# A change to a kernel

A Trainium2 kernel in raw Bass. Each change is traced through the code before it is run; then its result is given, and at the end why.

## The inputs

From the reference program:

~~~python
D_MODEL = 1024
BATCH = 1
SEQ = 1024
DEPTH = 1
CHUNK = 64
Q_BLOCK = 128
HEAD_DIM = 64
N_HEADS_FOX = 8
N_HEADS_DSA = 8
IDX_HEADS = 8
IDX_DIM = 64
TOPK_MAX = 256
ROPE_THETA = 10000.0
N_GROUPS = 4
EXPERTS_PER_GROUP = 8
N_EXPERTS = N_GROUPS * EXPERTS_PER_GROUP
TOP_K_INNER = 2
D_EXPERT = 512
EPS = 1e-6
W_FOX = N_HEADS_FOX * HEAD_DIM
W_DSA = N_HEADS_DSA * HEAD_DIM
IN_SPLITS = (W_FOX, W_FOX, W_FOX, N_HEADS_FOX,
             W_DSA, HEAD_DIM, HEAD_DIM,
             IDX_HEADS * IDX_DIM, IDX_DIM, IDX_HEADS,
             D_MODEL, D_MODEL)
IN_COLS = 3 * W_FOX + N_HEADS_FOX + W_DSA + 2 * HEAD_DIM + IDX_HEADS * IDX_DIM + IDX_DIM + IDX_HEADS + 2 * D_MODEL
POOL_WINDOWS = (2, 4, 8, 16)
POOL_GROUPS = len(POOL_WINDOWS)
POOL_WIDTH = D_MODEL // 2
POOL_GROUP_DIM = POOL_WIDTH // POOL_GROUPS
RNN_WIDTH = D_MODEL
RNN_HEADS = 16
RNN_HEAD_DIM = RNN_WIDTH // RNN_HEADS
RNN_CONV = 4
LRU_C = 8.0
D_FF = 3 * D_MODEL
FFN_CONV = 3
PLE_DIM = 256
N_BRANCH = 2
def setup_inputs(seed=0):
    out = dict(first_inputs(seed))
    for name, value in second_inputs(seed + 1).items():
        if name != "x":
            out[name + "_2"] = value
    return out
def setup_inputs(seed=0):
    import zlib
    import numpy as np
    out = dict(_drawn_inputs(seed))
    spreads = {}
    factors = {'norm1_g': 4.293,
     'b_gate': 8.0,
     'qn_fox': 8.0,
     'kn_fox': 8.0,
     'qn_dsa': 8.0,
     'kn_dsa': 8.0,
     'router_b_grp': 33.189,
     'router_b_exp': 30.842,
     'b_rg_gates_2': 21.748,
     'ffn_conv_b_2': 5.176,
     'g_ple_gate_2': 8.0,
     'g_ple_post_2': 3.818,
     'norm2_g': 3.838,
     'g_mix_pre_2': 2.877,
     'g_mix_post_2': 3.319,
     'pool_scale_2': 3.786,
     'g_ffn_post_2': 3.512}
    for name, (base, spread) in spreads.items():
        noise = np.random.default_rng([zlib.crc32(name.encode()), seed]).standard_normal(out[name].shape)
        drawn = base * np.exp(spread * noise) if base else spread * noise
        out[name] = __import__('jax').numpy.asarray(drawn.astype(out[name].dtype))
    for name, factor in factors.items():
        out[name] = (out[name] * factor).astype(out[name].dtype)
    return out
~~~

## The kernel

This version passes the check below. Parts that the changes do not touch are left out, as marked.

~~~python
from contextlib import ExitStack
import numpy as np
import concourse.bass as bass
from concourse import mybir
F32 = mybir.dt.float32
F32R = mybir.dt.float32r
BF16 = mybir.dt.bfloat16
I32 = mybir.dt.int32
ACT = mybir.ActivationFunctionType
ALU = mybir.AluOpType
AX = mybir.AxisListType
ds = bass.ds
P = 128
D = 1024
T = 1024
KD = D // P
NB = T // P
HALF = 512
# ... lines 19 to 24 left out
N_GRP, N_EXP, PER_GRP = 4, 32, 8
FE = 512
D_FF = 3072
POOL_WINDOWS = (2, 4, 8, 16)
LRU_C = 8.0
SLOTS = (2 * T + N_EXP * (P - 1)) // P
# ... lines 31 to 39 left out
class Chain:
# ... lines 41 to 49 left out
    def enter(self, i, per):
        self.off, self.start, self.per = i * per, self.n, per
    def leave(self, count):
        assert self.n - self.start == self.per, (self.n - self.start, self.per)
        self.n, self.off = self.start + self.per * count, 0
# ... lines 55 to 68 left out
        _at += _n
# ... lines 70 to 76 stand in the diff
for _name, _n in ITEMS:
    N0[_name] = _at
# ... lines 79 to 83 left out
def program(nc, A, out):
    alloc = nc.alloc_sbuf_tensor_at
    sems, suffix = {}, ""
    def S(name):
        if name not in sems:
            sems[name] = nc.alloc_semaphore(name=name + suffix)
        return sems[name]
# ... lines 91 to 100 left out
    o_bh, o_bl, o_c = o_b, o_b + 32768, o_b + 65536
# ... lines 102 to 105 left out
    Ah = alloc("Ah", [P, KD, T], F32R, offset=o_ah)
    Al = alloc("Al", [P, KD, T], F32R, offset=o_al)
    Bh = alloc("Bh", [P, KD, T], F32R, offset=o_bh)
    Bl = alloc("Bl", [P, KD, T], F32R, offset=o_bl)
    C = alloc("C", [P, KD, T], F32, offset=o_c)
    TT = alloc("TT", [P, 4, T], F32, offset=o_t)
    def small(name, shape, dt=F32):
        n = int(np.prod(shape[1:])) * (2 if dt == BF16 else 4)
        return alloc(name, shape, dt, offset=place((n + 31) // 32 * 32))
    ident = small("ident", [P, P])
# ... lines 116 to 132 left out
    def vec(name, j=0, n=1):
        return VEC[:, VCOL[name] + j:VCOL[name] + j + n]
# ... lines 135 to 166 left out
    R = lambda name, shape, off, dt=F32: alloc(name, shape, dt, offset=o_bh + 4096 + off)
# ... lines 168 to 183 left out
    rLf = R("rLf", [SLOTS + 1, P], 11296)
# ... lines 185 to 189 left out
    WTOK = small("WTOK", [P, 2, NB])
# ... lines 191 to 210 left out
    G12 = alloc("G12", [P, 2, NB, D], F32, offset=o_bl)
    RG = alloc("RG", [P, KD, T], F32, offset=o_bh)
    UP = alloc("UP", [P, 4, T], F32, offset=o_bl)
# ... lines 214 to 220 stand in the diff
    BG = alloc("BG", [P, KD, T], F32, offset=o_bl)
    PR = alloc("PR", [P, NB, 256], F32, offset=o_bl + 16384)
    pTh = alloc("pTh", [P, 2, T], F32R, offset=o_bl)
    pTl = alloc("pTl", [P, 2, T], F32R, offset=o_bl + 8192)
    assert at <= 229344, at
    acc = [nc.alloc_psum_tensor(f"acc{i}", [P, T], F32) for i in range(2)]
    XX = nc.alloc_psum_tensor("XX", [P, T], F32)
    X = [XX[:, i * HALF:(i + 1) * HALF] for i in range(2)]
    Y = nc.alloc_psum_tensor("Y", [P, T], F32)
    dram = lambda name, shape, dt=F32: nc.dram_tensor(name, shape, dt).ap()
# ... lines 231 to 236 left out
    ys = dram("ys", [2 * T, D])
# ... lines 238 to 243 left out
    w_lo, w_used = S("w_lo"), S("w_used")
    acc_free = [S("acc_free0"), S("acc_free1")]
# ... lines 246 to 250 left out
    W2 = A["w_in_2"][0].rearrange("(k p) n -> p k n", p=P)
# ... lines 252 to 258 left out
    landed = {}
# ... lines 260 to 266 left out
    block = stage.enter_context(nc.Block())
    chains = {}
    def chain(e, name):
        if name not in chains:
            chains[name] = Chain(e, S(f"{name}_step"))
        chains[name].e = e
        return chains[name]
    taken = [0, 0]
    def take(r):
        taken[r] += 1
        return taken[r] - 1 or None
    def product_run(pe, n0, n, ih, il, k=KD, k0=0):
        with pe.Fori(0, n // 2) as i:
            for r in range(2):
                product(pe, n0 + 2 * i + r, r, ih, il, k, k0, free=i + taken[r])
        taken[0] += n // 2
        taken[1] += n // 2
    def load(sp, n, r, src, k=KD, m=P, first=False, part=0):
        if not first:
            sp.wait_ge(w_lo, n - 1)
        sp.dma_start(wraw[:, r, 0:k, part:part + m], src).then_inc(w_land[r], 16)
    def load_run(sp, n0, n, src_of, k=KD):
        with sp.Fori(0, n // 2) as i:
            for r in range(2):
                load(sp, n0 + 2 * i + r, r, src_of(2 * i + r), k)
    def split(pool, n, r, land, k=KD, m=P, first=False):
        ch = chain(pool, "pool")
# ... lines 294 to 300 left out
    def split_run(pool, n0, n, k=KD):
        ch = chain(pool, "pool")
# ... lines 303 to 307 left out
    def product(pe, n, r, ih, il, k=KD, k0=0, m=P, free=None, ready=None, after=None, ahead=None):
# ... lines 309 to 324 left out
        last.then_inc(w_used, 1)
        if after is not None:
            after(k - 1)
    def ada_load(sp, dst, q, k, landed_sem):
        sp.dma_start(dst, A["ada_w"][0, k * P:(k + 1) * P, q * D:(q + 1) * D]).then_inc(landed_sem, 16)
# ... lines 330 to 341 left out
    def _(pool):
        ch = chain(pool, "pool")
# ... lines 344 to 351 left out
        ch(pool.affine_select(out=causb[:], in_=causb[:], compare_op=ALU.is_ge, fill=NEG, base=0,
# ... lines 353 to 359 stand in the diff
            sp.dma_start(xrows[:, b, :], A["x"][0, b * P:(b + 1) * P, :]).then_inc(S("x_in"), 16)
        for t, tile in enumerate(VECTORS):
            for name, n in tile:
                r0 = VCOL[name] - t * P
                if n == 1:
                    for h in range(2):
                        sp.dma_start(vrows[r0:r0 + 1, t, h * HD:(h + 1) * HD], A[name]).then_inc(S("vec_in"), 16)
# ... lines 367 to 369 left out
        sp.dma_start(fb[:], A["b_fgt"].broadcast_to([P, NH])).then_inc(S("vec_in"), 16)
        sp.dma_start(posi[:], A["positions"].broadcast_to([P, T])).then_inc(S("pos_in"), 16)
# ... lines 372 to 376 left out
        for n in range(2):
            load(sp, n, n, W1[:, :, C_IQ + n * P:C_IQ + (n + 1) * P], first=True)
        sp.wait_ge(S("xT_done"), 8)
# ... lines 380 to 390 stand in the diff
            if free is not None:
                pe.wait_ge(acc_free[m % 2], free)
            for b in range(NB):
                last = pe.transpose(acc[m % 2][:, b * P:(b + 1) * P], xrows[:, b, m * P:(m + 1) * P], ident[:])
            last.then_inc(S("xT_ps"), 1)
# ... lines 396 to 404 stand in the diff
            act.sem_inc(acc_free[m % 2], 1)
            act.sem_inc(S("xT_done"), 1)
# ... lines 407 to 417 stand in the diff
                dve.wait_ge(S(f"m_land{k}"), 16 * (q + 1))
                ada_rows(dve, ch, TT[:, 2 + q, :], adaraw[:, k, :], k)
            dve.sem_inc(S("ada_sum"), 1)
# ... lines 421 to 427 stand in the diff
        def _(act):
            ch = chain(act, "act")
# ... lines 430 to 438 left out
        def _(pe):
            if not on_pe:
                pe.wait_ge(S(tag + "_sum"), KD)
            for m in range(KD if on_pe else 1):
                if on_pe:
                    pe.wait_ge(S(tag + "_sq"), m + 1)
                add_mean(pe, tmp[:, m % 2 if on_pe else 2, :], m == 0, m == KD - 1 or not on_pe,
                         tag + ("_sum" if on_pe else "_mean"))
# ... lines 447 to 457 left out
    def add_mean(pe, squares, first, last, done):
        for h in range(2):
            ins = pe.matmul(Y[:, h * HALF:(h + 1) * HALF], meanD[:], squares[:, h * HALF:(h + 1) * HALF],
                            start=first, stop=last)
        ins.then_inc(S(done), 1)
    def root(act, tag, r, mean_done):
        ch = chain(act, "act")
        act.wait_ge(S(mean_done[0]), mean_done[1])
        ch(act.activation(r, Y[:], ACT.Ln, bias=eps[:]))
        ch(act.activation(r, r, ACT.Exp, scale=-0.5))
        act.sem_inc(S(tag + "_root"), 1)
    def newton_step(dve, ch, tag, r, t):
        dve.wait_ge(S(tag + "_root"), 1)
        ch(dve.scalar_tensor_tensor(t, r, -0.5, r, ALU.mult, ALU.mult))
        ch(dve.scalar_tensor_tensor(t, Y[:], EPS, t, ALU.add, ALU.mult))
        ch(dve.scalar_tensor_tensor(r, t, 1.5, r, ALU.add, ALU.mult))
# ... lines 474 to 517 left out
    def _(pe):
        for q in range(2):
            ada_columns(pe, TT[:, 2 + q, :], X[1][:, (1 - q) * 8:(1 - q) * 8 + 8], q + 1)
# ... lines 521 to 534 left out
    row = lambda t, j: t[:, ds(j, 1), :].rearrange("p a n -> p (a n)")
# ... lines 536 to 579 left out
    def _(pool):
        for n in range(Q0 + 12):
            split(pool, n, n % 2, landed[n], m=HD + 16 if n == 5 else P, first=n < 2)
# ... lines 583 to 653 left out
        ch = chain(act, "act")
# ... lines 655 to 777 left out
        ch = chain(dve, "dve")
# ... lines 779 to 800 left out
        z, e, l, t, fz, before = (FZ[:, k, :, :] for k in (0, 1, 2, 3, 4, 5))
# ... lines 802 to 980 left out
        ch = chain(dve, "dve")
# ... lines 982 to 1024 left out
    def _(act):
        ch = chain(act, "act")
# ... lines 1027 to 1058 left out
        for j in range(8):
            src = OF if j < 4 else OD
            act.activation(Ah[:, j, :], src[:, j % 4, :], ACT.Copy).then_inc(S("o_hi"), 1)
    @block.vector
    def _(dve):
        ch = chain(dve, "dve")
        for j in range(8):
            dve.wait_ge(S("o_hi"), 8 if j == 4 else j + 1)
            src = OF if j < 4 else OD
            ch(dve.tensor_tensor(Al[:, j, :], src[:, j % 4, :], Ah[:, j, :].bitcast(F32), ALU.subtract))
            dve.sem_inc(S("o_lo"), 1)
    @block.sync
    def _(sp):
# ... lines 1072 to 1080 left out
        sp.wait_ge(S("o_lo"), 8)
        for m in range(2):
            gate_pair(m, m)
        with sp.Fori(1, 4) as i:
            for r in range(2):
                weights(2 * i + r)
                sp.wait_ge(S("merged"), 2 * i + r - 1)
# ... lines 1088 to 1091 left out
    def _(pool):
        split_run(pool, N0["proj"], 16, k=4)
# ... lines 1094 to 1107 stand in the diff
        with dve.Fori(0, 4) as i:
            ch.enter(i, 8)
            for r in range(2):
                m = 2 * i + r
                dve.wait_ge(S(f"gate_in{r}"), i * 32 + 32)
                for g in range(2):
                    dve.wait_ge(w_used, 2 * m + N0["proj"] + g + 1)
                    ch(dve.tensor_tensor(TT[:, 2 * r + g, :], TT[:, 2 * r + g, :], acc[g][:], ALU.mult))
                    dve.sem_inc(acc_free[g], 1)
# ... lines 1117 to 1120 left out
                dve.sem_inc(S("merged"), 1)
            ch.leave(4)
        dve.wait_ge(S("x0T_in"), 16)
        for m in range(KD):
            dve.wait_ge(w_used, N0["wout"] + m + 1)
            ch(dve.scalar_tensor_tensor(C[:, m, :], acc[m % 2][:], MOD[:, 16 + m:17 + m], C[:, m, :],
                                        ALU.mult, ALU.add))
            dve.sem_inc(acc_free[m % 2], 1)
            dve.sem_inc(S("x1_done"), 1)
    @block.scalar
    def _(act):
        ch = chain(act, "act")
        with act.Fori(0, 4) as i:
            for r in range(2):
                m = 2 * i + r
                act.wait_ge(S("merge_sum"), m + 1)
                act.activation(row(Bh, m), TT[:, 2 * r, :], ACT.Copy).then_inc(S("merge_hi"), 1)
    @block.sync
    def _(sp):
# ... lines 1140 to 1142 left out
        sp.wait_ge(w_used, N0["wout"] + 8)
        sp.dma_start(rw[:, :, 0:N_GRP], A["router_w_grp"][0].rearrange("(k p) n -> p k n", p=P)).then_inc(S("rt_in"), 16)
        sp.dma_start(rw[:, :, N_GRP:], A["router_w_exp"][0].rearrange("(k p) n -> p k n", p=P)).then_inc(S("rt_in"), 16)
        sp.dma_start(rbias[:, 0:N_GRP], A["router_b_grp"].broadcast_to([P, N_GRP])).then_inc(S("rt_in"), 16)
        sp.dma_start(rbias[:, N_GRP:], A["router_b_exp"].broadcast_to([P, N_EXP])).then_inc(S("rt_in"), 16)
        sp.dma_start(rI[:], A["from_end"].broadcast_to([P, N_EXP])).then_inc(S("rt_in"), 16)
        sp.dma_start(rTk[:], A["result_row"]).then_inc(S("rt_in"), 16)
    def squares_after_merge(act, m):
        if m == 0:
            act.wait_ge(S("merged"), 8)
# ... lines 1153 to 1155 left out
    def _(dve):
        ch = chain(dve, "dve")
        dve.wait_ge(S("rt_in"), 16 * 6)
        ch(dve.tensor_copy(rwh[:], rw[:]))
        ch(dve.tensor_tensor(rwl[:], rw[:], rwh[:].bitcast(F32), ALU.subtract))
        dve.sem_inc(S("rt_split"), 1)
# ... lines 1162 to 1165 left out
    def _(sp):
        sp.dma_start(rZ[:], A["no_row"].broadcast_to([SLOTS + 1, P])).then_inc(S("none_in"), 16)
# ... lines 1168 to 1174 left out
    @block.gpsimd
# ... lines 1176 to 1182 stand in the diff
                                        rTk[:, k, b:b + 1], None).then_inc(S("scattered"), 16)
    @block.tensor
    def _(pe):
# ... lines 1186 to 1199 left out
        for b in range(NB):
            pe.wait_ge(acc_free[b % 2], take(b % 2))
# ... lines 1202 to 1205 left out
        for b in range(NB + 1):
            o = Y[:, HALF + b * N_EXP:HALF + (b + 1) * N_EXP]
            if b < NB:
# ... lines 1209 to 1217 stand in the diff
        act.wait_ge(S("logits"), 1)
        ch(act.activation(rLT[:], Y[0:LOGITS, :], ACT.Copy))
        act.sem_inc(S("logits"), 1)
        for b in range(NB):
            act.wait_ge(S("h2_turned"), b + 1)
            ch(act.activation(hrow[:, b, :], acc[b % 2][:], ACT.Copy))
            act.sem_inc(acc_free[b % 2], 1)
# ... lines 1225 to 1230 left out
    def _(dve):
        ch = chain(dve, "dve")
# ... lines 1233 to 1261 left out
        ch(dve.tensor_reduce(gw, grp, AX.X, ALU.add))
        ch(dve.tensor_scalar(norm, p2, 1.0, None, ALU.add))
# ... lines 1264 to 1270 stand in the diff
        for j in range(T // P):
            ch(dve.scalar_tensor_tensor(taken_by, number, float(j * P), taken_by, ALU.is_gt, ALU.add))
        ch(dve.tensor_tensor_scan(after, taken_by, taken_by, 0.0, ALU.add, ALU.bypass))
# ... lines 1274 to 1280 left out
        for k, o in enumerate((rO1, rO2)):
# ... lines 1282 to 1310 stand in the diff
    @block.sync
    def _(sp):
# ... lines 1313 to 1322 left out
        for q in range(5, UPS):
# ... lines 1324 to 1330 stand in the diff
            e = expert(s + 1)
# ... lines 1332 to 1346 left out
        sp.dma_start(RG[:], tiles(x1T)).then_inc(S("x1T_in"), 16)
# ... lines 1348 to 1472 left out
        slot(end, last=True)
        result(end)
        act.wait_ge(S("ys_free"), n + 1)
        act.sem_inc(S("experts_done"), 1)
    @block.vector
    def _(dve):
# ... lines 1479 to 1502 left out
        def slot(s, first=False, last=False):
# ... lines 1504 to 1517 left out
            dve.tensor_tensor(HTl[:], Y[:, 0:HALF].rearrange("p (m n) -> p m n", m=4), HTh[:].bitcast(F32),
                              ALU.subtract).then_inc(S("h_lo"), 1)
        end = last_slot(dve)
        slot(0, first=True)
        with dve.Fori(1, end) as s:
# ... lines 1523 to 1530 stand in the diff
    stage = ExitStack()
# ... lines 1532 to 1542 stand in the diff
        for m in range(KD):
            sp.wait_ge(S("x2_done"), m + 1)
            sp.dma_start(x2T[m * P:(m + 1) * P, :], C[:, m, :]).then_inc(S("x2T_st"), 16)
        sp.dma_start(pfix[:].rearrange("p g n -> p (g n)"), A["pool_fix"].broadcast_to([P, 64])).then_inc(S("fix_in"), 16)
        sp.wait_ge(S("bd_zero"), 1)
        for g in range(2):
            for h in range(2):
                sp.dma_start(bdr[h * HD:(h + 1) * HD, g, :, h * HD:(h + 1) * HD],
                             A["w_rg_gates_2"][0, g].rearrange("(j h) i o -> h i j o", h=2)[h])\
# ... lines 1552 to 1558 stand in the diff
        for j in range(4):
            split(pool, N0["pool"] + j, j % 2, landed[N0["pool"] + j])
            if j == 1:
# ... lines 1562 to 1569 stand in the diff
            if m >= 2:
                pe.wait_ge(S("x2_done"), m - 1)
            for b in range(NB):
                last = pe.transpose(turn_banks[m % 2][:, b * P:(b + 1) * P], G12[:, 0, b, m * P:(m + 1) * P], ident[:])
            last.then_inc(S("y_turned"), 1)
# ... lines 1575 to 1587 stand in the diff
        act.preload_act_table_set(LN_EXP)
# ... lines 1589 to 1607 stand in the diff
                dve.wait_ge(S("y_turned"), m + 1)
                ch(dve.scalar_tensor_tensor(C[:, m, :], turn_banks[m % 2][:], MOD[:, 40 + m:41 + m], RG[:, m, :],
                                            ALU.mult, ALU.add))
# ... lines 1611 to 1621 stand in the diff
            pe.wait_ge(S("xc_lo"), j + 1)
            pe.wait_ge(S("bd_split"), j + 1)
            pe.wait_ge(S("ri"), j + 1)
            for g in range(2):
                for h in range(2):
# ... lines 1627 to 1629 left out
                    pe.matmul(o, bdh[:, g, :], Bh[:, 1, cols], start=False, stop=False)
                    last = pe.matmul(o, bdl[:, g, :], Bh[:, 0, cols], start=False, stop=True)
            last.then_inc(S("rg_ps"), 1)
# ... lines 1633 to 1647 stand in the diff
        act.sem_inc(S("lru_ln"), 1)
        for r in range(2):
            act.sem_inc(S(f"gates2_st{r}"), 16)
        act.sem_inc(S("ri"), 1)
        def gate_tile(j, r):
            act.wait_ge(S("gate_raw"), 2 * j + r + 1)
            ch(act.activation(TT[:, 2 + r, :], TT[:, 2 + r, :], ACT.Sigmoid))
            act.dma_start(gates2[ds(j * 2 * P + r * P, P), :], TT[:, 2 + r, :]).then_inc(S(f"gates2_st{r}"), 16)
# ... lines 1656 to 1677 left out
            act.sem_inc(S("mult"), 1)
# ... lines 1679 to 1686 left out
        for j in range(KD):
            act.wait_ge(S("rg_raw"), j + 1)
            ch(act.activation(TT[:, j % 2, :], TT[:, j % 2, :], ACT.Gelu_apprx_tanh))
# ... lines 1690 to 1697 stand in the diff
        lam = vec("lru_lambda_2", 0, 8)
# ... lines 1699 to 1726 stand in the diff
        ch(dve.tensor_scalar(z, z, 1e-30, None, ALU.max))
# ... lines 1728 to 1735 left out
        def low(j):
# ... lines 1737 to 1741 left out
            ch(dve.tensor_tensor(Bh[:, 1, :], row(C, j), Bh[:, 0, :].bitcast(F32), ALU.subtract))
            dve.sem_inc(S("xc_lo"), 1)
# ... lines 1744 to 1750 stand in the diff
            gate_raw(j, 0)
# ... lines 1752 to 1769 left out
        with dve.Fori(0, 7) as j:
            ch.enter(j, 11)
# ... lines 1772 to 1807 stand in the diff
        def gate_pair(m, r):
            for g in range(2):
# ... lines 1810 to 1816 stand in the diff
            gate_pair(m, m)
        with sp.Fori(1, 4) as i:
            for r in range(2):
                weights(2 * i + r)
                sp.wait_ge(S("merged"), 2 * i + r - 1)
                gate_pair(2 * i + r, r)
        load_run(sp, N0["wo"], 8, lambda m: WO[:, :, ds(m * P, P)])
        sp.wait_ge(w_used, N0["mix"] + 16)
        sp.wait_ge(S("x2T_st"), 16 * KD)
# ... lines 1826 to 1833 stand in the diff
            for r in range(2):
                split(pool, N0["mix"] + 2 * i + r, r, i * 16 + landed[N0["mix"] + r], (4, 8)[r])
            ch.leave(8)
# ... lines 1837 to 1854 stand in the diff
        with dve.Fori(0, 4) as i:
            ch.enter(i, 8)
            for r in range(2):
                m = 2 * i + r
                dve.wait_ge(S(f"gate_in{r}"), i * 32 + 32)
                for g in range(2):
                    dve.wait_ge(w_used, 2 * m + N0["mix"] + g + 1)
                    ch(dve.tensor_tensor(TT[:, 2 * r + g, :], TT[:, 2 * r + g, :], acc[g][:], ALU.mult))
                    dve.sem_inc(acc_free[g], 1)
# ... lines 1864 to 1867 left out
                dve.sem_inc(S("merged"), 1)
            ch.leave(4)
    @block.scalar
    def _(act):
        ch = chain(act, "act")
        with act.Fori(0, 4) as i:
            for r in range(2):
                m = 2 * i + r
                act.wait_ge(S("merge_sum"), m + 1)
                act.activation(row(Ah, m), TT[:, 2 * r, :], ACT.Copy).then_inc(S("merge_hi"), 1)
    def after_product(tag, n0, gain, residual_in, stored, result, *split):
        def copied(act, m):
            act.wait_ge(w_used, n0 + m + 1)
            ch = chain(act, "act")
            ch(act.activation(C[:, m, :], acc[m % 2][:], ACT.Copy))
            act.sem_inc(acc_free[m % 2], 1)
# ... lines 1884 to 1898 left out
        def _(sp):
            next_weights(sp)
            for m in range(KD):
                sp.wait_ge(S(tag + "_added"), m + 1)
                sp.dma_start(result[m * P:(m + 1) * P, :], C[:, m, :]).then_inc(S(stored), 16)
# ... lines 1904 to 1910 left out
    def _(act):
        for m in range(KD):
            act.wait_ge(S("n4_added"), m + 1)
            split_rows("n5", m, act=act, gain=gain5)
            if m >= 2:
                act.wait_ge(S("n5_sum"), m - 1)
            act.activation(TT[:, m % 2, :], C[:, m, :], ACT.Square).then_inc(S("n5_sq"), 1)
        root(act, "n5", R5, ("n5_sum", KD))
    @block.tensor
    def _(pe):
        def after(j):
            pe.wait_ge(S("n5_sq"), j + 1)
            add_mean(pe, TT[:, j % 2, :], j == 0, j == KD - 1, "n5_sum")
        product(pe, N0["ffn0"], 0, Ah, Al, free=take(0), ready=(S("n5_lo"), 0), after=after)
    CH = D_FF // D
    for c in range(CH):
        n0 = N0[f"ffn{c}"]
        @block.sync
        def _(sp):
            with sp.Fori(0 if c else 1, 8) as j:
                for r in range(2):
                    load(sp, n0 + 2 * j + r, r, WUP[:, :, ds(j * P + (c * D + r * D_FF), P)])
            load_run(sp, n0 + 16, 8, lambda m: WDN[:, c * KD:(c + 1) * KD, ds(m * P, P)])
        @block.gpsimd
        def _(pool):
            split_run(pool, n0, 24)
        @block.tensor
        def _(pe):
            if c == 0:
                product(pe, n0 + 1, 1, Ah, Al, free=take(1))
# ... lines 1941 to 1948 stand in the diff
            if c == 0:
                newton_step(dve, ch, "n5", R5, TT[:, 2, :])
            with dve.Fori(0, 4) as i:
                ch.enter(i, 14)
                for r in range(2):
                    j = 2 * i + r
                    g, u = TT[:, 2 * r, :], TT[:, 1, :]
                    dve.wait_ge(w_used, 2 * j + n0 + 1)
                    ch(dve.tensor_tensor(u, acc[0][:], R5, ALU.mult))
                    dve.sem_inc(acc_free[0], 1)
# ... lines 1959 to 1965 left out
                    dve.wait_ge(w_used, 2 * j + n0 + 2)
                    ch(dve.tensor_tensor(u, acc[1][:], R5, ALU.mult))
                    dve.sem_inc(acc_free[1], 1)
# ... lines 1969 to 1973 left out
                    dve.sem_inc(S("hid_lo"), 1)
# ... lines 1975 to 2017 left out
    def _(sp):
        sp.wait_ge(w_used, N0["ffn2"] + 24)
        sp.dma_start(RG[:], tiles(x3T)).then_inc(S("x3T_in"), 16)
        sp.dma_start(PR[:], A["p_2"][0, 0].rearrange("(b p) n -> p b n", p=P)).then_inc(S("p_in"), 16)
# ... lines 2022 to 2026 left out
    def _(pe):
        pe.wait_ge(S("p_in"), 16)
        for k in range(2):
            pe.wait_ge(acc_free[k], take(k))
            for b in range(NB):
                last = pe.transpose(acc[k][:, b * P:(b + 1) * P], PR[:, b, k * P:(k + 1) * P], ident[:])
            last.then_inc(S("p_turned"), 1)
    mean_square("n7", C, TT, lambda act, m: act.wait_ge(S("n6_added"), m + 1), on_pe=True)
    @block.scalar
    def _(act):
        for k in range(2):
            act.wait_ge(S("p_turned"), k + 1)
            act.activation(pTh[:, k, :], acc[k][:], ACT.Copy).then_inc(S("p_hi"), 1)
    @block.vector
    def _(dve):
        ch = chain(dve, "dve")
        for k in range(2):
            dve.wait_ge(S("p_hi"), k + 1)
            ch(dve.tensor_tensor(pTl[:, k, :], acc[k][:], pTh[:, k, :].bitcast(F32), ALU.subtract))
            dve.sem_inc(acc_free[k], 1)
            dve.sem_inc(S("p_lo"), 1)
# ... lines 2048 to 2050 left out
    def _(sp):
        load_run(sp, N0["plep"] + 2, 6, lambda m: WPP[:, :, ds(m * P + 2 * P, P)], k=2)
        load_run(sp, N0["pleg"], 8, lambda m: WPG[:, :, ds(m * P, P)])
        sp.wait_ge(S("n6_added"), KD)
        sp.wait_ge(S("x4T_st"), 16 * KD)
        sp.dma_start(RG[:], tiles(x4T)).then_inc(S("x4T_in"), 16)
    @block.gpsimd
    def _(pool):
        split_run(pool, N0["plep"], 8, k=2)
        split_run(pool, N0["pleg"], 8)
    @block.tensor
    def _(pe):
        pe.wait_ge(S("p_lo"), 2)
        product_run(pe, N0["plep"], 8, pTh, pTl, 2)
# ... lines 2065 to 2068 left out
        ch = chain(act, "act")
# ... lines 2070 to 2073 left out
    def _(pe):
        pe.wait_ge(S("n7_lo"), KD)
        product_run(pe, N0["pleg"], 8, Ah, Al)
# ... lines 2077 to 2091 left out
        ch = chain(dve, "dve")
# ... lines 2093 to 2101 left out
    def _(pe):
        pe.wait_ge(S("result"), 1)
        for b in range(NB):
            pe.wait_ge(acc_free[b % 2], take(b % 2))
            for m in range(KD):
                last = pe.transpose(acc[b % 2][:, m * P:(m + 1) * P], C[:, m, b * P:(b + 1) * P], ident[:])
            last.then_inc(S("out_turned"), 1)
    @block.sync
    def _(sp):
        for b in range(NB):
            sp.wait_ge(S("out_row"), b + 1)
            sp.dma_start(out[0, b * P:(b + 1) * P, :], AF[:, b, :]).then_inc(S("out_st"), 16)
        sp.wait_ge(S("out_st"), 16 * NB)
# ... lines 2115 to 2146 left out
~~~

## The check

Each version is built for the chip and then run in the instruction-level simulator with its race detector on. The run must end, and the outputs must be finite and agree with the reference within bounds. A version can fail by a data race, a semaphore race, a deadlock, NaN or inf, wrong values, a read of memory that it has not written, or a refusal by the build. The simulator fills memory that was never written with NaN and refuses most reads of bytes that still belong to an earlier tile.

## Change 1, to the kernel above

~~~diff
--- before.py
+++ after.py
@@ -70,7 +70,7 @@
 C_FQ, C_FK, C_FV, C_FL, C_DQ, C_DK, C_DV, C_IQ, C_IK, C_IW, C_G = (
     0, 512, 1024, 1536, 1544, 2056, 2120, 2184, 2696, 2760, 2768)
 ITEMS = [("iq", 4), ("keys", 1), ("dviwfl", 1), ("gates", 16), ("fv", 4), ("qkd", 12), ("proj", 16), ("wout", 8),
-         ("pool", 4), ("rx", 8), ("g2", 16), ("rg", 8), ("poolw", 4), ("mix", 16), ("wo", 8),
+         ("pool", 4), ("rx", 8), ("g2", 16), ("rg", 4), ("pw_rg", 8), ("mix", 16), ("wo", 8),
          ("ffn0", 24), ("ffn1", 24), ("ffn2", 24), ("plep", 8), ("pleg", 8)]
 N0 = {}
 _at = 0
@@ -214,7 +214,7 @@
     bdr = alloc("bdr", [P, 2, 8, P], F32, offset=o_bl + 16384)
     bdh = alloc("bdh", [P, 2, P], F32R, offset=o_bl + 24576)
     bdl = alloc("bdl", [P, 2, P], F32R, offset=o_bl + 25600)
-    R3 = alloc("R3", [P, T], F32, offset=o_bl + 28672)
+    R3 = RG[:, 7, :]
     Bl2 = alloc("Bl2", [P, 4, T], F32R, offset=o_bl + 16384)
     Cl = alloc("Cl", [P, KD, T], F32R, offset=o_c)
     AF = alloc("AF", [P, KD, T], F32, offset=o_ah)
@@ -353,7 +353,7 @@
                               pattern=[[-1, P]], channel_multiplier=1))
         ch(pool.affine_select(out=strict[:], in_=strict[:], compare_op=ALU.is_gt, fill=0.0, base=0,
                               pattern=[[1, P]], channel_multiplier=-1))
-        pool.sem_inc(S("consts"), 1)
+        pool.sem_inc(S("setup"), 1)
     @block.sync
     def _(sp):
         for b in range(NB):
@@ -380,11 +380,11 @@
         sp.dma_start(tiles(x0T), C[:]).then_inc(S("x0T_st"), 16)
     @block.tensor
     def _(pe):
-        pe.wait_ge(S("consts"), 1)
+        pe.wait_ge(S("setup"), 1)
         pe.wait_ge(S("vec_in"), 16 * N_VEC)
         for t, n in enumerate(VROWS):
             last = pe.transpose(X[0][:, t * P:t * P + n], vrows[0:n, t, :], ident[0:n, 0:n])
-        last.then_inc(S("vecT"), 1)
+        last.then_inc(S("setup"), 1)
         pe.wait_ge(S("x_in"), 16 * NB)
         for m in range(KD):
             free = take(m % 2)
@@ -396,9 +396,9 @@
     @block.scalar
     def _(act):
         ch = chain(act, "act")
-        act.wait_ge(S("vecs"), 1)
+        act.wait_ge(S("setup"), 3)
         ch(act.activation(cact[:, 0, :], vec("c", 0, 8), ACT.Sigmoid))
-        act.sem_inc(S("csig"), 1)
+        act.sem_inc(S("setup"), 1)
         for m in range(KD):
             act.wait_ge(S("xT_ps"), m + 1)
             ch(act.activation(C[:, m, :], acc[m % 2][:], ACT.Copy))
@@ -407,11 +407,11 @@
     @block.vector
     def _(dve):
         ch = chain(dve, "dve")
-        dve.wait_ge(S("vecT"), 1)
+        dve.wait_ge(S("setup"), 2)
         for t, n in enumerate(VROWS):
             ch(dve.tensor_copy(VEC[:, t * P:t * P + n], X[0][:, t * P:t * P + n]))
-        dve.sem_inc(S("vecs"), 1)
-        dve.wait_ge(S("csig"), 1)
+        dve.sem_inc(S("setup"), 1)
+        dve.wait_ge(S("setup"), 4)
         ch(dve.tensor_tensor(cact[:, 1, :], cact[:, 0, :], vec("c", 0, 8), ALU.mult))
         for q in range(2):
             for k in range(KD):
@@ -421,7 +421,6 @@
         dve.wait_ge(S("ada_cols"), 2)
         ch(dve.tensor_tensor(MOD[:, 0:16], X[1][:, 0:16], vec("ada_b", 0, 16), ALU.add))
         ch(dve.scalar_tensor_tensor(gm[:, 0, :], MOD[:, 8:16], 1.0, vec("norm1_g", 0, 8), ALU.add, ALU.mult))
-        dve.sem_inc(S("gm1"), 1)
     LN_EXP = "natural_log_exp_and_others"
     def mean_square(tag, src, tmp, wait, summed=0, on_pe=False):
         @block.scalar
@@ -1094,14 +1093,16 @@
         split_run(pool, N0["wout"], 8)
     @block.tensor
     def _(pe):
-        pe.wait_ge(S("o_lo"), 8)
-        with pe.Fori(0, 8) as m:
+        for r in range(2):
+            product(pe, N0["proj"] + r, r, Ah, Al, 4, 4 * r, free=take(r), ready=(S("o_lo"), 4 * r))
+        with pe.Fori(0, 7) as m:
             for r in range(2):
-                product(pe, 2 * m + N0["proj"] + r, r, Ah, Al, 4, 4 * r, free=m + taken[r])
-        taken[0] += 8
-        taken[1] += 8
-        pe.wait_ge(S("merged"), 8)
-        product_run(pe, N0["wout"], 8, Bh, Bl)
+                product(pe, 2 * m + N0["proj"] + 2 + r, r, Ah, Al, 4, 4 * r, free=m + taken[r])
+        taken[0] += 7
+        taken[1] += 7
+        product(pe, N0["wout"], 0, Bh, Bl, free=take(0), ready=(S("merged"), 0))
+        product(pe, N0["wout"] + 1, 1, Bh, Bl, free=take(1))
+        product_run(pe, N0["wout"] + 2, 6, Bh, Bl)
     @block.vector
     def _(dve):
         ch = chain(dve, "dve")
@@ -1176,7 +1177,7 @@
     def _(pool):
         pool.wait_ge(S("none_st"), 16)
         pool.wait_ge(S("rt_in"), 16 * 6)
-        pool.wait_ge(S("placed"), 1)
+        pool.wait_ge(S("routed"), 2)
         for k in range(2):
             for b in range(NB):
                 pool.indirect_dma_start(slotlist, bass.IndirectOffsetOnAxis(ap=POS[:, k, b:b + 1], axis=0),
@@ -1209,9 +1210,9 @@
                 last = pe.matmul(o, strict[:], rOb[:, b, :], start=True, stop=(b == 0))
             for c in range(b):
                 last = pe.matmul(o, onesb[:], rOb[:, c, :], start=(b == NB and c == 0), stop=(c == b - 1))
-        last.then_inc(S("ranks"), 1)
-        pe.wait_ge(S("list_f"), 1)
-        pe.transpose(X[0][:, 0:SLOTS + 1], rLf[:], ident[0:SLOTS + 1, 0:SLOTS + 1]).then_inc(S("list_turned"), 1)
+        last.then_inc(S("routed"), 1)
+        pe.wait_ge(S("routed"), 4)
+        pe.transpose(X[0][:, 0:SLOTS + 1], rLf[:], ident[0:SLOTS + 1, 0:SLOTS + 1]).then_inc(S("routed"), 1)
     @block.scalar
     def _(act):
         ch = chain(act, "act")
@@ -1264,7 +1265,7 @@
         ch(dve.tensor_tensor(norm, norm, gw, ALU.mult))
         ch(dve.reciprocal(WTOK[:, 0, :], norm))
         ch(dve.tensor_tensor(WTOK[:, 1, :], WTOK[:, 0, :], p2, ALU.mult))
-        dve.wait_ge(S("ranks"), 1)
+        dve.wait_ge(S("routed"), 1)
         number, taken_by, after, before = (rNt[:, k, :] for k in range(4))
         ch(dve.tensor_copy(number, Y[:, HALF + NB * N_EXP:HALF + (NB + 1) * N_EXP]))
         ch(dve.memset(taken_by, 0.0))
@@ -1282,29 +1283,29 @@
             ch(dve.tensor_tensor(rT[:], o[:], rK[:], ALU.mult))
             ch(dve.tensor_reduce(top, rT[:], AX.X, ALU.add))
             ch(dve.tensor_copy(POS[:, k, :], top))
-        dve.sem_inc(S("placed"), 1)
+        dve.sem_inc(S("routed"), 1)
         for s in range(SLOTS + 1):
             ch(dve.tensor_scalar(number, after, float(s), None, ALU.is_le, ALU.add, accum_out=rSi[:, s:s + 1]))
         ch(dve.tensor_scalar(rSi[:], rSi[:], float(N_EXP - 1), None, ALU.min))
         ch(dve.tensor_copy(SLOTE[:], rSi[:]))
-        dve.sem_inc(S("slots"), 1)
+        dve.sem_inc(S("routed"), 1)
         dve.wait_ge(S("list_in"), 16)
         ch(dve.tensor_copy(rLf[:], rLi[:]))
-        dve.sem_inc(S("list_f"), 1)
-        dve.wait_ge(S("list_turned"), 1)
+        dve.sem_inc(S("routed"), 1)
+        dve.wait_ge(S("routed"), 5)
         ch(dve.tensor_copy(DST[:], X[0][:, 0:SLOTS + 1]))
         ch(dve.tensor_scalar(rSi[:], X[0][:, 0:SLOTS + 1], 0.5, -0.25, ALU.mult, ALU.add))
         ch(dve.tensor_scalar(rSi[:], rSi[:], ROUND, None, ALU.add))
         ch(dve.tensor_scalar(rSi[:], rSi[:], ROUND, None, ALU.subtract))
         ch(dve.tensor_copy(IDX[:], rSi[:]))
         ch(dve.memset(Xs[:], 0.0))
-        dve.sem_inc(S("idx_in"), 1)
+        dve.sem_inc(S("routed"), 1)
     EW1 = A["exp_w1"].rearrange("l e (k p) n -> (l e k) p n", p=P)
     EW3 = A["exp_w3"].rearrange("l e (k p) n -> (l e k) p n", p=P)
     EW2 = A["exp_w2"].rearrange("l e (k p) n -> (l e k) p n", p=P)
     piece = lambda t, i: t[ds(i, 1)].rearrange("a p n -> p (a n)")
     def slot_count(e):
-        e.wait_ge(S("slots"), 1)
+        e.wait_ge(S("routed"), 1)
         return e.value_load(NSL[0:1, 0:1], min_val=2 * T // P, max_val=SLOTS)
     def last_slot(e):
         return e.value_load(NSL[0:1, 1:2], min_val=2 * T // P - 1, max_val=SLOTS - 1)
@@ -1324,7 +1325,7 @@
             up_piece(e, q)
         for q in range(UPS, PIECES):
             down_piece(e, q)
-        sp.wait_ge(S("idx_in"), 1)
+        sp.wait_ge(S("routed"), 6)
         for q in range(5):
             up_piece(e, q)
         def up_after(s):
@@ -1523,8 +1524,25 @@
             slot(s)
         slot(end, last=True)
         place(end)
+    def sum_rows(dve, b):
+        ch = chain(dve, "dve")
+        dve.wait_ge(S(f"y_in{b}"), 16)
+        ch(dve.tensor_scalar(G12[:, 0, b, :], G12[:, 0, b, :], WTOK[:, 0, b:b + 1], None, ALU.mult))
+        ch(dve.scalar_tensor_tensor(G12[:, 0, b, :], G12[:, 1, b, :], WTOK[:, 1, b:b + 1], G12[:, 0, b, :],
+                                    ALU.mult, ALU.add))
+        dve.sem_inc(S("y_sum"), 1)
+    @block.sync
+    def _(sp):
+        sp.wait_ge(S("experts_done"), 1)
+        for b in range(NB):
+            sp.dma_start(G12[:, :, b, :], ys[2 * b * P:2 * (b + 1) * P, :].rearrange("(p k) n -> p k n", k=2))\
+              .then_inc(S(f"y_in{b}"), 16)
+    @block.vector
+    def _(dve):
+        for b in range(3):
+            sum_rows(dve, b)
     stage.close()
-    lasting = [n for n in sems if n.startswith(("w_", "acc_free")) or n in ("x1T_in", "act_step", "dve_step", "pool_step")]
+    lasting = [n for n in sems if n.startswith(("w_", "acc_free", "y_in")) or n in ("x1T_in", "y_sum", "act_step", "dve_step", "pool_step")]
     nc.clear_and_free_semaphores([sems[n] for n in sems if n not in lasting])
     nc.all_engine_barrier()
     sems, suffix = {n: sems[n] for n in lasting}, "_b2"
@@ -1532,11 +1550,13 @@
     block = stage.enter_context(nc.Block())
     turn_banks = (acc[1], XX)
     gain3 = lambda m: vec("g_mix_pre_2", m)
+    def raw_out(act, g):
+        act.wait_ge(w_used, N0["pool"] + g + 1)
+        chain(act, "act")(act.activation(UP[:, g, :], acc[g % 2][:], ACT.Copy))
+        act.sem_inc(acc_free[g % 2], 1)
+        act.sem_inc(S("u_out"), 1)
     @block.sync
     def _(sp):
-        for b in range(NB):
-            sp.dma_start(G12[:, :, b, :], ys[2 * b * P:2 * (b + 1) * P, :].rearrange("(p k) n -> p k n", k=2))\
-              .then_inc(S(f"y_in{b}"), 16)
         in2 = lambda c0: lambda j: W2[:, :, ds(j * P + c0, P)]
         for j in range(4):
             load(sp, N0["pool"] + j, j % 2, W2[:, :, j * P:(j + 1) * P])
@@ -1552,7 +1572,11 @@
                   .then_inc(S("bd_in"), 16)
         load_run(sp, N0["rx"], 8, in2(512))
         load_run(sp, N0["g2"], 16, in2(2560))
-        load_run(sp, N0["rg"], 8, in2(1536))
+        load_run(sp, N0["rg"], 4, in2(1536))
+        for g in range(4):
+            n = N0["pw_rg"] + 2 * g
+            load(sp, n, 0, A["pool_w_2"][0, g].rearrange("p (a n) -> p a n", a=1), k=1)
+            load(sp, n + 1, 1, W2[:, :, 1536 + (4 + g) * P:1536 + (5 + g) * P])
     @block.gpsimd
     def _(pool):
         ch = chain(pool, "pool")
@@ -1562,8 +1586,12 @@
                 pool.wait_ge(S("y_turned"), KD)
                 ch(pool.memset(bdr[:], 0.0))
                 pool.sem_inc(S("bd_zero"), 1)
-        for name, n in (("rx", 8), ("g2", 16), ("rg", 8)):
+        for name, n in (("rx", 8), ("g2", 16), ("rg", 4)):
             split_run(pool, N0[name], n)
+        for g in range(4):
+            for r in range(2):
+                n = N0["pw_rg"] + 2 * g + r
+                split(pool, n, r, landed[n], (1, KD)[r])
     @block.tensor
     def _(pe):
         def turn(m):
@@ -1575,13 +1603,13 @@
         def ahead(j):
             if j + 2 < KD:
                 turn(j + 2)
-        def after(j):
-            pe.wait_ge(S("n3_sq"), j + 1)
-            add_mean(pe, TT[:, j % 2, :], j == 0, j == KD - 1, "n3_sum")
         pe.wait_ge(S("y_sum"), NB)
         turn(0)
         turn(1)
-        product(pe, N0["pool"], 0, Ah, Al, free=take(0), ready=(S("n3_lo"), 0), ahead=ahead, after=after)
+        product(pe, N0["pool"], 0, Ah, Al, free=take(0), ready=(S("n3_lo"), 0), ahead=ahead)
+        product(pe, N0["pool"] + 1, 1, Ah, Al, free=take(1))
+        pe.wait_ge(S("n3_sum"), KD)
+        add_mean(pe, TT[:, 2, :], True, True, "n3_mean")
     @block.scalar
     def _(act):
         ch = chain(act, "act")
@@ -1589,19 +1617,20 @@
         for m in range(KD):
             act.wait_ge(S("x2_done"), m + 1)
             split_rows("n3", m, act=act, gain=gain3)
+        for m in range(KD):
             if m >= 2:
                 act.wait_ge(S("n3_sum"), m - 1)
             act.activation(TT[:, m % 2, :], C[:, m, :], ACT.Square).then_inc(S("n3_sq"), 1)
-        root(act, "n3", R3[:], ("n3_sum", KD))
+        for g in range(2):
+            raw_out(act, g)
+        root(act, "n3", R3, ("n3_mean", 1))
+        for g in range(2, 4):
+            raw_out(act, g)
     @block.vector
     def _(dve):
         ch = chain(dve, "dve")
-        for b in range(NB):
-            dve.wait_ge(S(f"y_in{b}"), 16)
-            ch(dve.tensor_scalar(G12[:, 0, b, :], G12[:, 0, b, :], WTOK[:, 0, b:b + 1], None, ALU.mult))
-            ch(dve.scalar_tensor_tensor(G12[:, 0, b, :], G12[:, 1, b, :], WTOK[:, 1, b:b + 1], G12[:, 0, b, :],
-                                        ALU.mult, ALU.add))
-            dve.sem_inc(S("y_sum"), 1)
+        for b in range(3, NB):
+            sum_rows(dve, b)
         dve.wait_ge(S("x1T_in"), 16)
         for m in range(KD + 1):
             if m < KD:
@@ -1611,11 +1640,17 @@
                 dve.sem_inc(S("x2_done"), 1)
             if m:
                 split_rows("n3", m - 1, dve=dve, gain=gain3)
-        newton_step(dve, ch, "n3", R3[:], TT[:, 3, :])
+        for m in range(KD):
+            dve.wait_ge(S("n3_sq"), m + 1)
+            if m == 0:
+                ch(dve.tensor_copy(TT[:, 2, :], TT[:, 0, :]))
+            else:
+                ch(dve.tensor_tensor(TT[:, 2, :], TT[:, 2, :], TT[:, m % 2, :], ALU.add))
+            dve.sem_inc(S("n3_sum"), 1)
+        newton_step(dve, ch, "n3", R3, TT[:, 3, :])
     RZ, IN_, LG = RG[:, 2, :], RG[:, 3, :], RG[:, 4, :]
     @block.tensor
     def _(pe):
-        product(pe, N0["pool"] + 1, 1, Ah, Al, free=take(1))
         product_run(pe, N0["pool"] + 2, 10, Ah, Al)
         with pe.Fori(0, 8) as j:
             product(pe, 2 * j + N0["g2"], 0, Ah, Al, free=j + taken[0])
@@ -1633,15 +1668,15 @@
             product(pe, 2 * j + N0["g2"] + 1, 1, Ah, Al, free=j + taken[1])
         taken[0] += 8
         taken[1] += 8
-        product_run(pe, N0["rg"], 8, Ah, Al)
+        product_run(pe, N0["rg"], 4, Ah, Al)
+        for g in range(4):
+            n = N0["pw_rg"] + 2 * g
+            pe.wait_ge(S("d_lo"), g + 1)
+            product(pe, n, 0, Bl2, Bl, 1, g, free=take(0))
+            product(pe, n + 1, 1, Ah, Al, free=take(1))
     @block.scalar
     def _(act):
         ch = chain(act, "act")
-        for g in range(4):
-            act.wait_ge(w_used, N0["pool"] + g + 1)
-            ch(act.activation(UP[:, g, :], acc[g % 2][:], ACT.Copy))
-            act.sem_inc(acc_free[g % 2], 1)
-            act.sem_inc(S("u_out"), 1)
         act.wait_ge(S("lru_abs"), 1)
         ch(act.activation(sp8[:, 1, :], sp8[:, 0, :], ACT.Exp, scale=-1.0))
         ch(act.activation(sp8[:, 2, :], sp8[:, 1, :], ACT.Ln, bias=1.0))
@@ -1690,8 +1725,9 @@
             act.sem_inc(S("rg_out"), 1)
             act.wait_ge(S("lru_out"), j + 1)
             act.activation(Bh[:, j, :], C[:, j, :], ACT.Copy).then_inc(S("lru_hi"), 1)
-        for g in range(4):
-            act.activation(Ah[:, g, :], UP[:, g, :], ACT.Copy).then_inc(S("d_hi"), 1)
+            if j < 4:
+                act.wait_ge(S("pooled"), j + 1)
+                act.activation(Bl2[:, j, :], UP[:, j, :], ACT.Copy).then_inc(S("d_hi"), 1)
     @block.vector
     def _(dve):
         ch = chain(dve, "dve")
@@ -1699,28 +1735,28 @@
         z, e, l = (sp8[:, k, :] for k in range(3))
         ch(dve.scalar_tensor_tensor(z, lam, -1.0, lam, ALU.mult, ALU.max))
         dve.sem_inc(S("lru_abs"), 1)
-        dve.wait_ge(S("fix_in"), 16)
-        for g, w in enumerate(POOL_WINDOWS):
+        def pooled(g, w):
             dve.wait_ge(S("u_out"), g + 1)
-            ch(dve.tensor_tensor(UP[:, g, :], UP[:, g, :], R3[:], ALU.mult))
-            s, d, k = UP[:, g, :], 1, 0
+            ch(dve.tensor_tensor(UP[:, g, :], UP[:, g, :], R3, ALU.mult))
+            s, d, k = UP[:, g, :], 1, 2
             while d < w:
                 ch(dve.tensor_copy(TT[:, k, 0:d], s[:, 0:d]))
                 ch(dve.tensor_tensor(TT[:, k, d:], s[:, d:], s[:, 0:T - d], ALU.add))
-                s, d, k = TT[:, k, :], 2 * d, 1 - k
+                s, d, k = TT[:, k, :], 2 * d, 5 - k
             ch(dve.tensor_scalar(s, s, 1.0 / w, None, ALU.mult))
             ch(dve.tensor_tensor(s[:, 0:16], s[:, 0:16], pfix[:, g, :], ALU.mult))
             ch(dve.tensor_tensor(UP[:, g, :], s, UP[:, g, :], ALU.subtract))
-            for j in range(2 * g, 2 * g + 2):
-                r = j % 2
-                dve.wait_ge(w_used, N0["rx"] + j + 1)
-                x, u = C[:, j, :], TT[:, 2 + r, :]
-                ch(dve.tensor_tensor(u, acc[r][:], R3[:], ALU.mult))
-                dve.sem_inc(acc_free[r], 1)
-                ch(dve.tensor_scalar(x, u, vec("conv_w_2", j + 24), vec("conv_b_2", j), ALU.mult, ALU.add))
-                for back in range(1, 4):
-                    ch(dve.scalar_tensor_tensor(x[:, back:], u[:, 0:T - back], vec("conv_w_2", j + 8 * (3 - back)),
-                                                x[:, back:], ALU.mult, ALU.add))
+            dve.sem_inc(S("pooled"), 1)
+        for j in range(8):
+            r = j % 2
+            dve.wait_ge(w_used, N0["rx"] + j + 1)
+            x, u = C[:, j, :], TT[:, 2 + r, :]
+            ch(dve.tensor_tensor(u, acc[r][:], R3, ALU.mult))
+            dve.sem_inc(acc_free[r], 1)
+            ch(dve.tensor_scalar(x, u, vec("conv_w_2", j + 24), vec("conv_b_2", j), ALU.mult, ALU.add))
+            for back in range(1, 4):
+                ch(dve.scalar_tensor_tensor(x[:, back:], u[:, 0:T - back], vec("conv_w_2", j + 8 * (3 - back)),
+                                            x[:, back:], ALU.mult, ALU.add))
         dve.sem_inc(S("xc"), 1)
         dve.wait_ge(S("lru_ln"), 1)
         ch(dve.tensor_scalar(z, e, 1.0, 1.0, ALU.add, ALU.subtract))
@@ -1744,7 +1780,7 @@
         def gate_raw(j, r):
             dve.wait_ge(w_used, 2 * j + N0["g2"] + r + 1)
             dve.wait_ge(S(f"gates2_st{r}"), j * 16 + 16)
-            ch(dve.tensor_tensor(TT[:, 2 + r, :], acc[r][:], R3[:], ALU.mult))
+            ch(dve.tensor_tensor(TT[:, 2 + r, :], acc[r][:], R3, ALU.mult))
             dve.sem_inc(acc_free[r], 1)
             dve.sem_inc(S("gate_raw"), 1)
         def tile(j, last):
@@ -1772,36 +1808,37 @@
             tile(j, False)
             ch.leave(7)
         tile(7, True)
-        with dve.Fori(0, 4) as i:
-            ch.enter(i, 6)
-            for r in range(2):
-                j = 2 * i + r
-                dve.wait_ge(w_used, j + N0["rg"] + 1)
-                ch(dve.tensor_tensor(TT[:, r, :], acc[r][:], R3[:], ALU.mult))
-                dve.sem_inc(acc_free[r], 1)
-                dve.sem_inc(S("rg_raw"), 1)
-                dve.wait_ge(S("rg_out"), j + 1)
-                ch(dve.tensor_tensor(row(C, j), row(C, j), TT[:, r, :], ALU.mult))
-                dve.sem_inc(S("lru_out"), 1)
-                dve.wait_ge(S("lru_hi"), j + 1)
-                ch(dve.tensor_tensor(row(Cl, j), row(C, j), row(Bh, j).bitcast(F32), ALU.subtract))
-                dve.sem_inc(S("lru_lo"), 1)
-            ch.leave(4)
-        for g in range(4):
-            dve.wait_ge(S("d_hi"), g + 1)
-            ch(dve.tensor_tensor(Al[:, g, :], UP[:, g, :], Ah[:, g, :].bitcast(F32), ALU.subtract))
-            dve.sem_inc(S("d_lo"), 1)
-        for g in range(4):
-            dve.wait_ge(w_used, N0["poolw"] + g + 1)
-            ch(dve.tensor_scalar(TT[:, g % 2, :], acc[g % 2][:], vec("pool_scale_2", g), None, ALU.mult))
-            dve.sem_inc(acc_free[g % 2], 1)
-            ch(dve.tensor_copy(Bl[:, g, :], TT[:, g % 2, :]))
-            ch(dve.tensor_tensor(Bl2[:, g, :], TT[:, g % 2, :], Bl[:, g, :].bitcast(F32), ALU.subtract))
-            dve.sem_inc(S("py_lo"), 1)
+        dve.wait_ge(S("fix_in"), 16)
+        for r in range(2):
+            dve.wait_ge(S(f"gates2_st{r}"), 16 * 9)
+        for j in range(KD):
+            g = j - 4
+            if g >= 0:
+                dve.wait_ge(w_used, N0["pw_rg"] + 2 * g + 1)
+                ch(dve.tensor_scalar(TT[:, 2, :], acc[0][:], vec("pool_scale_2", g), None, ALU.mult))
+                dve.sem_inc(acc_free[0], 1)
+                ch(dve.tensor_copy(Bl[:, g, :], TT[:, 2, :]))
+                ch(dve.tensor_tensor(Bl2[:, g, :], TT[:, 2, :], Bl[:, g, :].bitcast(F32), ALU.subtract))
+                dve.sem_inc(S("py_lo"), 1)
+            n, r = (N0["rg"] + j, j % 2) if j < 4 else (N0["pw_rg"] + 2 * g + 1, 1)
+            u = TT[:, j % 2, :]
+            dve.wait_ge(w_used, n + 1)
+            ch(dve.tensor_tensor(u, acc[r][:], R3, ALU.mult))
+            dve.sem_inc(acc_free[r], 1)
+            dve.sem_inc(S("rg_raw"), 1)
+            dve.wait_ge(S("rg_out"), j + 1)
+            ch(dve.tensor_tensor(C[:, j, :], C[:, j, :], u, ALU.mult))
+            dve.sem_inc(S("lru_out"), 1)
+            dve.wait_ge(S("lru_hi"), j + 1)
+            ch(dve.tensor_tensor(Cl[:, j, :], C[:, j, :], Bh[:, j, :].bitcast(F32), ALU.subtract))
+            dve.sem_inc(S("lru_lo"), 1)
+            if j < 4:
+                pooled(j, POOL_WINDOWS[j])
+                dve.wait_ge(S("d_hi"), j + 1)
+                ch(dve.tensor_tensor(Bl[:, j, :], UP[:, j, :], Bl2[:, j, :].bitcast(F32), ALU.subtract))
+                dve.sem_inc(S("d_lo"), 1)
     @block.sync
     def _(sp):
-        for g in range(4):
-            load(sp, N0["poolw"] + g, g % 2, A["pool_w_2"][0, g].rearrange("p (a n) -> p a n", a=1), k=1)
         def weights(m):
             load(sp, 2 * m + N0["mix"], 0, WPO[:, :, ds(m * P, P)], k=4)
             load(sp, 2 * m + N0["mix"] + 1, 1, WRO[:, :, ds(m * P, P)])
@@ -1810,7 +1847,7 @@
                 sp.dma_start(TT[:, 2 * r + g, :], gates2[ds(m * P + g * D, P), :]).then_inc(S(f"gate_in{r}"), 16)
         for m in range(2):
             weights(m)
-        sp.wait_ge(S("py_lo"), 4)
+        sp.wait_ge(S("lru_lo"), KD)
         for r in range(2):
             sp.wait_ge(S(f"gates2_st{r}"), 16 * 9)
         for m in range(2):
@@ -1826,8 +1863,6 @@
         sp.dma_start(RG[:], tiles(x2T)).then_inc(S("x2T_in"), 16)
     @block.gpsimd
     def _(pool):
-        for g in range(4):
-            split(pool, N0["poolw"] + g, g % 2, landed[N0["poolw"] + g], k=1)
         ch = chain(pool, "pool")
         with pool.Fori(0, 8) as i:
             ch.enter(i, 2)
@@ -1837,18 +1872,17 @@
         split_run(pool, N0["wo"], 8)
     @block.tensor
     def _(pe):
-        for g in range(4):
-            pe.wait_ge(S("d_lo"), g + 1)
-            product(pe, N0["poolw"] + g, g % 2, Ah, Al, 1, g, free=take(g % 2))
         pe.wait_ge(S("py_lo"), 4)
-        pe.wait_ge(S("lru_lo"), KD)
-        with pe.Fori(0, 8) as m:
-            product(pe, 2 * m + N0["mix"], 0, Bl, Bl2, 4, free=m + taken[0])
-            product(pe, 2 * m + N0["mix"] + 1, 1, Bh, Cl, free=m + taken[1])
-        taken[0] += 8
-        taken[1] += 8
-        pe.wait_ge(S("merged"), 8)
-        product_run(pe, N0["wo"], 8, Ah, Al)
+        product(pe, N0["mix"], 0, Bl, Bl2, 4, free=take(0))
+        product(pe, N0["mix"] + 1, 1, Bh, Cl, free=take(1), ready=(S("lru_lo"), 0))
+        with pe.Fori(0, 7) as m:
+            product(pe, 2 * m + N0["mix"] + 2, 0, Bl, Bl2, 4, free=m + taken[0])
+            product(pe, 2 * m + N0["mix"] + 3, 1, Bh, Cl, free=m + taken[1])
+        taken[0] += 7
+        taken[1] += 7
+        product(pe, N0["wo"], 0, Ah, Al, free=take(0), ready=(S("merged"), 0))
+        product(pe, N0["wo"] + 1, 1, Ah, Al, free=take(1))
+        product_run(pe, N0["wo"] + 2, 6, Ah, Al)
     @block.vector
     def _(dve):
         ch = chain(dve, "dve")
@@ -1941,8 +1975,9 @@
                 product_run(pe, n0 + 2, 14, Ah, Al)
             else:
                 product_run(pe, n0, 16, Ah, Al)
-            pe.wait_ge(S("hid_lo"), 8 * c + 8)
-            product_run(pe, n0 + 16, 8, Bh, Bl)
+            product(pe, n0 + 16, 0, Bh, Bl, free=take(0), ready=(S("hid_lo"), 8 * c))
+            product(pe, n0 + 17, 1, Bh, Bl, free=take(1))
+            product_run(pe, n0 + 18, 6, Bh, Bl)
         @block.vector
         def _(dve):
             ch = chain(dve, "dve")
~~~

### Trace

1. Hunks, in order.
   - ITEMS: rg drops to 4; "pw_rg" 8 replaces poolw 4. The total stays 12.
   - R3 becomes RG[:, 7, :].
   - consts, vecT, vecs and csig merge into semaphore "setup". gm1 is dropped.
   - proj, wout, wo and ffn-down peel their first two products, using ready=.
   - ranks, placed, slots, list_f, list_turned and idx_in merge into "routed".
   - ys loads and three sum_rows move ahead of the stage boundary. y_in* and y_sum are kept.
   - The n3 squares are summed on the vector engine in TT[:, 2]; UP copies move into raw_out.
   - Pooling, pool products and rg products interleave through Bl2, Bl, acc[0] and acc[1].
   - The mix section peels its first pair.

2. "setup" by hand. Pool increments to 1. PE waits 1, and its last transpose makes 2. The vector engine waits 2, copies VEC and makes 3. ScalarE waits 3 and makes 4. The vector engine waits 4. Each increment is gated by the wait before it, so the sequence is total and every threshold names one event. gm1 was incremented after MOD and gm. Its waiter, if any, is not printed, so nothing printed rests on it.

3. proj peel. PE formerly waited for o_lo 8; now r=0 uses ready=(o_lo, 0) over k 0..3, and r=1 uses base 4, Ah rows 4..7. The o_lo increments go in j order, so base + k + 1 would reach 8. The body of product is left out, but n5 already uses the same argument form, `ready=(S("n5_lo"), 0)`. Counts are 2 + 7*2 = 16, and wout 2 + 6 = 8, which match ITEMS. ffn gives 2 + 6 = 8.

4. "routed" by hand. The old names map as follows.
   - PE: `last.then_inc(S("routed"), 1)` gives 1 (ranks).
   - Vector: `dve.wait_ge(S("routed"), 1)`, then the count and scan work, then POS, then the increment to 2 (placed).
   - Vector: a loop over SLOTS + 1 writes rSi, `ch(dve.tensor_copy(SLOTE[:], rSi[:]))`, then the increment to 3 (slots).
   - Vector: after list_in, rLf, increment to 4. PE waits 4 and makes 5. Vector waits 5, writes DST and IDX, and makes 6.

   The chain of increments is ordered, so no threshold can be met by two alternative increments. Pool waits 2 before reading POS, which fits placed. SP waits 6 where it waited for idx_in, which fits.

5. The remaining waiter: `def slot_count(e): e.wait_ge(S("routed"), 1)`, formerly `S("slots"), 1`. The old event is now value 3, not 1. Does value 1 cover the reads? `e.value_load(NSL[0:1, 0:1], ...)` follows at once. Value 1 is PE's rank matmul. At that moment the vector engine has only just been released to run `number`, `taken_by`, the T // P accumulations, the scan, POS and the slot loop. NSL's writer is in unprinted lines. SLOTE's writer is printed, after the increment to 2 and before the one to 3. The slot count derives from the rank counts, which the vector engine reads from Y only after its own wait for 1. Hence no printed line puts NSL's or SLOTE's write before an increment that this wait needs.

6. Can another line supply the missing order? Take PE, the vector engine, SP and ScalarE.
   - PE executes `pe.wait_ge(S("routed"), 4)` earlier in its queue, so its later loads are covered.
   - The vector engine wrote them itself through `ch`, which waits for each write, and calls last_slot directly.
   - SP loads expert pieces up to q = PIECES before `sp.wait_ge(S("routed"), 6)`; these pieces depend on the expert chosen per slot through SLOTE, and the 6 comes too late for them. Lines 1313 to 1322 are unseen; even a wait there on the list would follow value 2, not the slot table at 3.
   - ScalarE's last printed waits are logits and h2_turned. The h2 turns come before the rank matmuls in PE's code, and neither wait touches the slot table.

   Engines order each other only through semaphores; the Trainium skill's architecture page calls unsynchronised access to the same memory a real hazard. The old wait at slots gave that edge to every caller; value 1 does not. The read of the slot table and the vector write are unordered.

7. What does the early read find? The vector engine has dozens of dependent instructions between 1 and 3, so a caller released at 1 may also read bytes never written, or a bad expert index. The underlying fault is still a read and a write with no edge between them, which the race detector reports.

8. Early ys loads. SP waits experts_done, which ScalarE raises after ys_free; G12 is then filled. The vector engine's sum_rows(0..2) follows `place(end)` in its own queue. y_in and y_sum are in `lasting`, so the clear does not touch pending DMA increments. b = 3..7 follow, and PE's y_sum 8 is met.

9. R3 in RG[:, 7] lies in Bh[:, 7]. x2 for m = 7 reads RG row 7 before n3_sum reaches 8, and root writes R3 after n3_mean, which follows n3_sum 8. ScalarE overwrites Bh[:, 7] after lru_out 8, which follows the last R3 product on the vector engine. Ordered.

10. pw_rg interleave. For j = 0..3, UP[:, j] is pooled, ScalarE copies to Bl2[:, j], and the vector engine writes Bl[:, j] over the very bytes of UP[:, j], with matching elements. PE waits d_lo g + 1. At j = 4, w_used for pw g = 0 precedes the overwrites of Bl[:, 0] and Bl2[:, 0]. TT[:, 2] and TT[:, 3] are free after gates2_st reaches 16*9. acc[0] and acc[1] alternate, each freed by the vector engine, and no cycle of waits shows.

11. Weighing. The setup chain, G12 and Bl reuse close on printed lines. The slot_count threshold of 1 does not: NSL and SLOTE come after it. A never-written read is possible as the same fault's other face, but the missing order is there on every schedule. The forecast is a data race on the slot tables between the vector engine's writes and another engine's register loads.

Verdict before the run: it fails with a data race (chance of passing: 5 in 100).

### Result

The version read memory that it had not written, or went out of bounds.

~~~text
RuntimeError: Attempt to read data for sbuf tensor NSL_134 (id: 91) accessed memory that's uninitialized
~~~

## Trying a fix

Step 5 of the trace found this fault. `NSL_134` is the tensor in `e.value_load(NSL[0:1, 0:1], ...)`, released at `routed` value 1. Value 3 restores the old `slots` event and also covers `SLOTE`; value 2 precedes the write of `SLOTE`. The other merged thresholds match their old events.

~~~diff
--- before.py
+++ after.py
@@ -1306,5 +1306,5 @@
     piece = lambda t, i: t[ds(i, 1)].rearrange("a p n -> p (a n)")
     def slot_count(e):
-        e.wait_ge(S("routed"), 1)
+        e.wait_ge(S("routed"), 3)
         return e.value_load(NSL[0:1, 0:1], min_val=2 * T // P, max_val=SLOTS)
     def last_slot(e):
~~~

At value 3 the vector engine has passed every write that the old `slots` event covered, so the loads of the slot tables are ordered. Increments 4, 5 and 6 each come after the third, so the wait has no semaphore race, and none of the first three needs anything behind a `slot_count` call. The remaining risk is a hidden second fault: the left-out waiters of `gm1`, or the reuse of `Bl2`, `RG` and `TT` in later parts that the failed run never reached. Chance of passing: 88 in 100.

The patched version passed the check.

The pass confirms threshold 3 and bears out that no second fault stops this check; the patched version was not run on a chip. The patch cures the fault. The write of `NSL` stands in left-out lines, so that it comes before the third increment is inferred from the old `slots` event and the pass. The patch restores the order of the old `slots` event, adds none beyond it, and keeps the merged counter and the rest of the change. No other printed wait on `routed` or `setup` needs mending. No run tested the other hunks alone.

## Why change 1 failed

The deciding rule comes from the code: where the increments of a merged counter come in one fixed order, a wait on it must name a value no lower than the position of the increment that announces its data, unless something else, such as another wait or an explicit drain, already supplies that order. Before the change, `slots` had one increment, placed after the copy into `SLOTE`, so its value 1 named that event alone.

A chip could be harmed too. The Trainium skill's architecture page says that engines synchronize only through semaphores, so the load could take stale SBUF bytes as the slot count. What it would then do was not run.

The trace in hindsight. Steps 5 and 6 reached the cause. Step 7 named the never-written read but then went wrong: "The underlying fault is still a read and a write with no edge between them, which the race detector reports." The missing edge is real; which check would speak first was assumed. The vector engine still had the count, scan, POS and slot loops between values 1 and 3, so an early load of never-written bytes was the likelier first stop. Step 11 and the verdict repeated the error.

The claims of step 4 about the mapped waits hold, and so do those of step 6 about the vector engine's own order and PE's wait for 4. What step 6 says of SP rests partly on unprinted lines. Steps 8 to 10 named no second fault, and the patched version showed none.

To carry over. When several one-shot semaphores are merged into one counter, number every increment and check each remaining wait against the position of the event it used to name, helper functions included. Where the wait falls short by a long stretch of the writer's work and the buffer has no earlier writer, expect the uninitialized-read failure before a race report.
